# A change to a kernel

A Trainium2 kernel in raw Bass. Each change is traced through the code before it is run; then its result is given, and at the end why.

## The inputs

From the reference program:

~~~python
D_MODEL = 1024
BATCH = 1
SEQ = 256
DEPTH = 2
N_A = DEPTH // 2
N_B = DEPTH - N_A
HEAD_DIM = 64
CHUNK = 128
N_SG = 12
SG_WIDTH = N_SG * HEAD_DIM
DIL_PAIRS = ((128, 1), (512, 4), (2048, 16))
HEADS_PER_DIL = 4
N_DIL_HEADS = HEADS_PER_DIL * len(DIL_PAIRS)
DIL_Q_WIDTH = N_DIL_HEADS * HEAD_DIM
DIL_OUT_WIDTH = HEADS_PER_DIL * HEAD_DIM
N_MEM = 256
MEM_HEADS = 4
MEM_WIDTH = MEM_HEADS * HEAD_DIM
N_EXPERTS = 16
N_EXPERT_GROUPS = 4
EXPERTS_PER_GROUP = N_EXPERTS // N_EXPERT_GROUPS
TOP_K = 2
D_EXPERT = 1024
MOE_BLOCK = 128
ALPHA = (2 * DEPTH) ** 0.25
BETA = (8 * DEPTH) ** -0.25
LN_EPS = 1e-5
ATT_SCALE = 1.0 / math.sqrt(HEAD_DIM)
DEPTH_2 = 1
GRID_W = 64
MEM_LEN = 256
N_BRANCHES = 3
RET_HEADS = 4
RET_QK_DIM = 128
RET_V_DIM = 256
RET_CHUNK = 128
ROPE_BASE = 10000.0
NA_HEADS = 8
NA_HEAD_DIM = 64
NA_ROWS = 8
NA_COLS = 16
XA_HEADS = 4
XA_HEAD_DIM = 128
MOE_GROUPS = 4
MOE_EXPERTS_PER_GROUP = 4
MOE_TOP_K = 2
MOE_D_FF = 512
RMS_EPS = 1e-6
GN_EPS = 1e-5
def setup_inputs(seed=0):
    out = dict(first_inputs(seed))
    for name, value in second_inputs(seed + 1).items():
        if name != "x":
            out[name + "_2"] = value
    return out
def setup_inputs(seed=0):
    import zlib
    import numpy as np
    out = dict(_drawn_inputs(seed))
    spreads = {}
    factors = {'sg_ln_g': 8.0,
     'sg_ln_b': 2.734,
     'ret_norm_gain_2': 37.502,
     'na_rpb_2': 21.359,
     'g_mem_2': 8.0,
     'b_router_expert_2': 64.0,
     'g_final_2': 8.733,
     'g_ffn_2': 6.824,
     'b_router_group_2': 7.82}
    for name, (base, spread) in spreads.items():
        noise = np.random.default_rng([zlib.crc32(name.encode()), seed]).standard_normal(out[name].shape)
        drawn = base * np.exp(spread * noise) if base else spread * noise
        out[name] = jnp.asarray(drawn.astype(out[name].dtype))
    for name, factor in factors.items():
        out[name] = (out[name] * factor).astype(out[name].dtype)
    return out
~~~

## The kernel

This version passes the check below. Parts that the changes do not touch are left out, as marked.

~~~python
import math
import numpy as np
import concourse.bass as bass
from concourse import mybir
from concourse.alu_op_type import AluOpType as ALU
F32 = mybir.dt.float32
I32 = mybir.dt.int32
ACT = mybir.ActivationFunctionType
AX = mybir.AxisListType
P = 128
T, D = 256, 1024
TC, DC = T // P, D // P
DEPTH = 2
ALPHA = (2 * DEPTH) ** 0.25
LN_EPS, GN_EPS, RMS_EPS = 1e-5, 1e-5, 1e-6
HD = 64
# ... lines 17 to 20 left out
DIL_HEADS = 4
N_EXP, N_GRP, PER_GRP = 16, 4, 4
RET_HEADS, RET_QK, RET_V = 4, 128, 256
NA_HEADS, NA_ROWS, NA_COLS, GRID_W = 8, 8, 16, 64
XA_HEADS = 4
BIG = 1e30
RING = 6
# ... lines 28 to 35 left out
C_IDENT, C_FLIP, C_BEFORE, C_ONES, C_IOTA = 0, 128, 256, 384, 512
C_EARLIER, C_NAMASK, C_MHALF, C_ALPHA = 640, 656, 720, 728
C_N = 856
def constants():
# ... lines 40 to 62 left out
    half = RET_QK // 2
# ... lines 64 to 66 left out
    return {
        "const": c,
        "dist": np.ascontiguousarray(dist.astype(np.float32)),
        "later": np.ascontiguousarray(np.concatenate([fwd, bwd] + rope, 1).astype(np.float32)),
    }
SLOPES = [float(np.float32(2.0) ** np.float32(-8.0 * k / 12)) for k in range(1, 13)]
W_N = 15616
L0 = dict(memN=8960, memT=0, sgw=4096, swT=5632, u=7424, gv=8960, qmT=10496, oT=2048, p=11008, pT=12032, bs=14336)
# ... lines 75 to 81 stand in the diff
NA = dict(qT=3072, kT=6144, v=2048, gate=4096, p=11264, oT=7168, pT=0)
RET = dict(q=0, k=1024, qT=2048, kT=3072, v=4096, rg=6144, D=8192, sd=10240, tmp=11264, y=0, yT=4096, gate=2048)
W_AB, W_ROPE = 14336, 15360
# ... lines 85 to 89 left out
MOE = dict(h=0, silu=512, y=1024, hT=1536, pick=2048, pickg=2304, pickT=2560, acc=4224)
NORM_ORDER = ["gv", "ln1_0", "ln2_0", "mem", "ln1_1", "ln2_1", "mix", "gn", "ffn", "final"]
NORM_AT = {name: 2 * (n + 1) for n, name in enumerate(NORM_ORDER)}
def build(nc, a, out):
    from contextlib import ExitStack
    with ExitStack() as ctx:
# ... lines 96 to 99 left out
        xT = sb("xT", [P, DC, T])
        xe = xT[:].rearrange("p c t -> p (c t)").rearrange("p (b c s) -> p b c s", b=2, c=DC)
        mkv = sb("mkv", [P, DEPTH, 2, 512])
        prm = sb("prm", [P, 2, 2, D])
        con = sb("con", [P, C_N])
# ... lines 105 to 110 stand in the diff
        br2 = sb("br2", [P, TC, 20])
        dec = sb("dec", [P, 8])
        stats = sb("stats", [P, 8, 6])
        mv8 = sb("mv8", [P, 8, 2])
        var8 = sb("var8", [P, 8])
        rstd = sb("rstd", [P, 8])
# ... lines 117 to 129 left out
        psum_all = ctx.enter_context(nc.psum_tensor("psum", [P, 8, 512], F32))
        psum = [psum_all[:, i, :] for i in range(8)]
        RB = {"v": psum[0:4], "a": psum[4:8]}
        sems = {}
        def S(name):
            if name not in sems:
                sems[name] = ctx.enter_context(nc.semaphore(name))
            return sems[name]
        def W(at, *shape):
            n = int(np.prod(shape))
            ap = work[:, at:at + n]
            if len(shape) == 1:
                return ap
            names = "abc"[:len(shape)]
            return ap.rearrange(f"p ({' '.join(names)}) -> p {' '.join(names)}", **dict(zip(names, shape)))
        ident = con[:, C_IDENT:C_IDENT + P]
        flip = con[:, C_FLIP:C_FLIP + P]
        before = con[:, C_BEFORE:C_BEFORE + P]
# ... lines 148 to 181 left out
        class Attention:
# ... lines 183 to 201 left out
            def tiles(self, n):
# ... lines 203 to 209 left out
            def out(self, n):
                return self.out0 + n // 2 + 1
        att_0 = Attention(MEM_HEADS, HD, [L0["p"], L0["p"] + 512], [L0["pT"] + 512 * k for k in range(4)])
        att_m = Attention(MEM_HEADS, HD, L1_MEM["p"], L1_MEM["pT"])
        att_d = Attention(DIL_HEADS, HD, L1_DIL["p"], L1_DIL["pT"], order=(1, 0), sources=3)
        att_x = Attention(XA_HEADS, P, [XA["p"], XA["p"] + 512], [XA["pT"] + 512 * k for k in range(4)])
        att_n = Attention(NA_HEADS, HD, [NA["p"], NA["p"] + 512], [NA["pT"] + 512 * k for k in range(4)])
        def plus(a, b):
            return a + b if not isinstance(a, int) else b + a
        class Pass:
# ... lines 220 to 247 left out
            def sem(self, name):
                return S(("more_" if self.more else "moe_") + name)
# ... lines 250 to 263 left out
            def there(self, i, B):
                return self.sem("piece%d" % self.place[i]), plus(16 * (i // RAW + 1), B["piece"]) if self.more else self.landed[i]
# ... lines 266 to 291 left out
        def _(pe):
# ... lines 293 to 295 left out
            def bank(r, product=None, by=None):
                j = taken[r]
                taken[r] += 1
                if j >= BANKS:
                    pe.wait_ge(*emptied[r][j - BANKS])
                if by is None:
                    key = product + "_" + r
                    made[key] = made.get(key, 0) + 1
                    by = (S(key), made[key])
                emptied[r].append(by)
                return RB[r][j % BANKS]
            def full(r, ins):
                ins.then_inc(S(r + "_full"), 1)
                return (S(r + "_full"), taken[r])
            def wait_made(product):
                for r in "va":
                    if product + "_" + r in made:
                        pe.wait_ge(S(product + "_" + r), made[product + "_" + r])
# ... lines 314 to 321 stand in the diff
                        pe.wait_ge(S(loaded[t]), 16)
                    if norm is not None:
# ... lines 324 to 332 stand in the diff
                    ins = pe.matmul(b[:, cols_at[0]:cols_at[1]], lhsT=lhsT(c), rhs=rhs(c), start=(c == 0), stop=(c == k - 1))
                return ins
            def nat(w, act, k, n, r, product, pack=False):
                if not pack:
                    for t in range(TC):
                        done = tile(w, act, k, n, t, r, product)
                    return done
                b = bank(r, product)
# ... lines 341 to 350 left out
            def two_turned(w, act, k, j, r, product):
                b = bank(r, product)
                for cc in range(2):
                    f = (2 * j + cc) * P
                    ins = gemm(b, (cc * T, (cc + 1) * T), lambda c: w[:, c, f:f + P], lambda c: act[:, c, :], k)
                return full(r, ins)
            def as_cols(n, at=0, width=512):
                return chunk(n)[:, at:at + 8 * width].rearrange("p (c n) -> p c n", c=8)
            def as_rows(n):
                return chunk(n).rearrange("p (c n) -> p c n", c=4)
            def scores(A, n, q, keys, bias=None):
                t, heads = A.pairs[n]
                width = A.width(n)
                for first in range(0, A.sources, A.together(n)):
                    banks = []
# ... lines 366 to 388 left out
            def values(A, n, v):
                pe.wait_ge(S("att_pT_a"), max(A.upto[n], A.upto[n + 1]))
                b = bank("v", by=(S("att_o"), A.out(n)))
                for m in (n, n + 1):
                    t, heads = A.pairs[m]
                    pT, tiles = A.pT(m), A.tiles(m)
# ... lines 395 to 429 left out
            def keep(k, last):
                acc = W(MOE["acc"], TC, 2, 512)
# ... lines 432 to 440 left out
            def experts(ph, p, first, end, closing=False):
                sem, B = ph.sem, ph.base(p)
                g_bank, u_bank, y_bank, m_bank = psum[4:8]
                h, y, hT = W(MOE["h"], 512), W(MOE["y"], 512), W(MOE["hT"], 4, 2, CAP)
                pick, pickg, pickT = W(MOE["pick"], TC, P), W(MOE["pickg"], TC, P), W(MOE["pickT"], TC, P)
                F = ph.cols
                halves = range(DC // 2), range(DC // 2, DC)
                def gather(g, half, to):
                    pe.wait_ge(sem("pick"), plus(4 * (g + 1), B["pick"]))
                    for c in range(4):
                        at = (4 * half + c) * P
                        for t in range(TC):
                            ins = pe.matmul(to[:, c * P:(c + 1) * P], lhsT=x[:, t, at:at + P], rhs=pick[:, t, :],
                                            start=(t == 0), stop=(t == TC - 1))
                    ins.then_inc(sem("gathered"), 1)
                def piece(matrix, e, q):
                    i = ph.at(matrix, e, q)
                    pe.wait_ge(*ph.there(i, B))
# ... lines 459 to 463 left out
                def up(matrix, to, e, chunks):
                    per = PIECE // ph.width
                    for c in chunks:
                        q, b = divmod(c, per)
                        if b == 0:
                            piece(matrix, e, q)
                        w = ph.room(ph.at(matrix, e, q))[:, b * ph.width:(b + 1) * ph.width]
                        lhsT = xe[:, e // 2 % 2, c, e % 2 * CAP:(e % 2 + 1) * CAP]
                        ins = in_halves(to, F, lhsT, w, c == 0, c == DC - 1)
                        if b == per - 1:
                            ins.then_inc(sem("used"), 1)
                def down(e):
                    for c in range(2 * F // P):
# ... lines 477 to 479 left out
                        if b == 2 and ph.at("down", e, q) == ph.pieces - 1 and not ph.more:
                            pe.wait_ge(sem("tail"), 16 + B["tail"])
# ... lines 482 to 485 left out
                def scatter(e):
                    pe.wait_ge(sem("y"), plus(e + 1, B["y"]))
                    pe.wait_ge(sem("pickT"), plus(e + 1, B["pickT"]))
                    for t in range(TC):
                        for half in range(2):
                            rows_h = slice(half * CAP, (half + 1) * CAP)
                            ins = pe.matmul(psum[2 * t + half], lhsT=pickT[rows_h, t, :], rhs=y[rows_h, :],
                                            start=(e == 0 and not ph.more), stop=(e == N_EXP - 1 and closing))
                            if e == N_EXP - 1 and closing:
                                ins.then_inc(sem("scattered"), 1)
                def turn_h(e):
                    pe.wait_ge(sem("h"), plus(e + 1, B["h"]))
                    for c in range(F // P):
                        ins = pe.transpose(y_bank[:, c * P:(c + 1) * P], h[:, c * P:(c + 1) * P], ident)
# ... lines 500 to 532 stand in the diff
                    down(e)
                if end == N_EXP:
                    scatter(N_EXP - 1)
            def expert_layer(k):
# ... lines 537 to 540 left out
                early = N_EXP - LAST[k]
# ... lines 542 to 566 left out
            wait_made("memT")
            memT = W(L0["memT"], DC, T)
# ... lines 569 to 577 left out
            def mem_parts(qT, l):
                mk = mkv[:, l, 0, :].rearrange("p (c m) -> p c m", c=2)
# ... lines 580 to 586 left out
            wait_made("qm")
            wait_made("mkv")
# ... lines 589 to 614 left out
            pe.wait_ge(S("norm"), NORM_AT["gv"])
# ... lines 616 to 625 left out
            pe.wait_ge(S("att_o"), att_0.out(2))
            oT = W(L0["oT"], 2, T)
            pe.wait_ge(S("con_in"), 16)
            freed[n], freed[n + 1] = by_tiles([as_cols(n), as_cols(n + 1)], lambda c: xT[:, c, :] if c < 6 else oT[:, c - 6, :], DC, "z"); n += 2
            turn(x, DC, "xT", "ln1_0", between=lambda: turned(as_cols(n, 0, 256), memT, DC, 2, "a", "mkv"))
            pe.wait_ge(S("wr_in"), 16)
            route(wr, 16, 1, lambda: nat(as_cols(n, 2048, 256), memT, DC, 256, "a", "mkv", pack=True))
# ... lines 633 to 643 stand in the diff
            scores(att_m, 0, q, keys)
            w = as_cols(n)
            two_turned(w, xT, DC, 0, "a", "qkv")
            scores(att_m, 1, q, keys)
            turn_weights(att_m, 0)
            freed[n] = two_turned(w, xT, DC, 1, "a", "qkv"); n += 1
            scores(att_m, 2, q, keys)
            turn_weights(att_m, 1)
            w = as_cols(n)
            two_turned(w, xT, DC, 0, "a", "qkv")
            scores(att_m, 3, q, keys)
            values(att_m, 0, v)
            turn_weights(att_m, 2)
            freed[n] = two_turned(w, xT, DC, 1, "a", "qkv"); n += 1
# ... lines 658 to 663 stand in the diff
                return qT[head(hh), hh // 2, t * P:(t + 1) * P]
            def dil_k(h, g):
                hh = g * DIL_HEADS + h
# ... lines 667 to 680 left out
            scores(att_d, 3, dil_q, dil_k)
            turn_weights(att_d, 2)
            wait_made("qkv")
            values(att_d, 0, dil_v)
            turn_weights(att_d, 3)
            values(att_d, 2, dil_v)
            pe.wait_ge(S("att_o"), att_d.out(2))
# ... lines 688 to 696 stand in the diff
            expert_layer(1)
            n += phases[1].chunks
            freed[n] = nat(as_cols(n), memT, DC, 512, "a", "xa"); n += 1
            turn(W(XA["H"], TC, D), DC, "xT", "mix")
            wait_made("xT")
            freed[n] = turned(as_cols(n), xT, DC, 4, "a", "xa"); n += 1
            wait_made("xa")
            qT, kT, mv2 = W(XA["qT"], 4, T), mk2, W(XA["mv"], TC, 512)
# ... lines 705 to 738 left out
            pe.wait_ge(S("att_o"), att_x.out(2))
# ... lines 740 to 787 left out
            pe.wait_ge(S("att_o"), att_n.out(6))
# ... lines 789 to 831 left out
        def _(act):
            took = [0]
            counted = {}
            def bank():
                took[0] += 1
                act.wait_ge(S("a_full"), took[0])
                return RB["a"][(took[0] - 1) % BANKS]
# ... lines 839 to 842 left out
            def empty(dst, product, func=ACT.Copy, n=512, scale=None):
                b = bank()
                src = b[:, 0:n]
                if len(dst.shape) == 3:
                    src = src.rearrange("p (a b) -> p a b", a=dst.shape[1])
                kw = {} if scale is None else {"scale": scale}
                act.activation(dst, src, func, **kw).then_inc(S(product + "_a"), 1)
            def turn(dst, tiles, product, between=None):
                for job in range(1, tiles // 2, 2):
                    t, j = divmod(job, tiles // 4)
                    if t > 0 and between is not None:
                        between()
                    empty(dst[:, 4 * j:4 * j + 4, t * P:(t + 1) * P], product)
# ... lines 856 to 861 left out
            def weights(A, n):
                for a_ in range(2):
                    I = A.task(n, a_)
                    act.wait_ge(S("att_nm"), I + 1)
                    p = A.p(n)[:, a_, :]
                    src = A.bank[n, a_][:, 0:T] if A.sources == 1 else p
                    act.activation(p, src, ACT.Exp, bias=att_mx[:, I:I + 1], scale=-1.0,
                                   accum_out=att_sum[:, I:I + 1]).then_inc(S("att_p"), 1)
            def turn_weights(A, n):
                if n >= len(A.pT_at):
                    act.wait_ge(S("att_o"), A.out(n - len(A.pT_at)))
# ... lines 873 to 877 left out
            def routed(k):
                act.wait_ge(S("logit_max"), k)
                e, lgt, nm, sm = rt[:, 1, :], rt[:, 0, :], rsm[:, 0, :], rsm[:, 1, :]
                if k < 3:
                    for c in range(TC):
                        act.activation(e[:, c * 16:(c + 1) * 16], lgt[:, c * 16:(c + 1) * 16], ACT.Exp, bias=nm[:, c:c + 1],
                                       accum_out=sm[:, c:c + 1]).then_inc(S("logit_exp"), 1)
                else:
                    act.activation(rt[:, 3, :], rt[:, 2, :], ACT.Exp).then_inc(S("logit_exp"), 1)
                    act.activation(rsm[:, 3, :], rsm[:, 2, :], ACT.Exp).then_inc(S("logit_exp"), 1)
            def experts(ph, p, first, end):
# ... lines 889 to 895 stand in the diff
                def gate(e):
                    act.wait_ge(sem("used"), plus(ph.at("gate", e, ph.nq - 1) + 1, B["used"]))
                    if e > 0:
                        act.wait_ge(sem("h"), plus(e, B["h"]))
                    act.activation(silu[:, 0:F], g_bank[:, 0:F], ACT.Silu).then_inc(sem("silu"), 1)
# ... lines 901 to 914 stand in the diff
                    act.copy(y, y_bank).then_inc(sem("y"), 1)
            def expert_layer(k):
                early = N_EXP - LAST[k]
# ... lines 918 to 920 left out
                with act.If(fills > CAP):
                    experts(phases[k], None, early, N_EXP)
                    extras[k].again(act, experts)
                with act.Else():
# ... lines 925 to 931 stand in the diff
            gv, u = W(L0["gv"], TC, SGW), W(L0["u"], 6, T)
            empty(W(L0["qmT"], 2, T), "qm", scale=-HD ** -0.5)
            empty(gv[:, :, 512:SGW], "gv", ACT.Gelu)
# ... lines 935 to 947 left out
            turn(xT, DC, "xT", between=lambda: empty(mkv[:, 1, 0, :], "mkv"))
            routed(1)
            empty(mkv[:, 1, 1, :], "mkv")
            expert_layer(0)
            turn(xT, DC, "xT")
# ... lines 953 to 958 stand in the diff
            turn_weights(att_m, 0)
            empty(qT[:, 2:4, :], "qkv", scale=-HD ** -0.5)
            weights(att_m, 2)
            turn_weights(att_m, 1)
            empty(kT[:, 0:2, :], "qkv")
            weights(att_m, 3)
            turn_weights(att_m, 2)
# ... lines 966 to 971 stand in the diff
            turn_weights(att_d, 0)
            empty(v[:, 0, 0:512], "qkv")
            weights(att_d, 2)
            turn_weights(att_d, 1)
            empty(v[:, 1, 0:512], "qkv")
# ... lines 977 to 996 stand in the diff
            empty(qT[:, 0:2, :], "xa", scale=-P ** -0.5)
            empty(qT[:, 2:4, :], "xa", scale=-P ** -0.5)
            gate = W(XA["gate"], TC, D)
# ... lines 1000 to 1053 left out
            turn(W(RET["qT"], 4, T), 4, "rqk")
            turn(W(RET["kT"], 4, T), 4, "rqk")
            for h in range(RET_HEADS):
                empty(y[:, :, h * RET_V:(h + 1) * RET_V], "ret_y")
            gate = W(RET["gate"], TC, D)
            for half in range(2):
                nat(gate[:, :, half * 512:(half + 1) * 512], 512, "gate", ACT.Sigmoid)
            turn(W(RET["yT"], DC, T), DC, "oT")
# ... lines 1062 to 1068 stand in the diff
            for c in range(TC):
                for half in range(2):
                    act.wait_ge(phases[2].sem("scattered"), 4 * 2 + 2 * c + half + 1)
                    act.activation(W(MOE["acc"], TC, 2, 512)[:, c, half, :], psum[2 * c + half], ACT.Square,
                                   accum_out=att_sum[:, 2 * c + half:2 * c + half + 1]).then_inc(S("squared"), 1)
        @block.vector
        def _(dve):
            took = [0]
            counted = {"dve_step": 0, "centered": 0, "squared": 0, "rstd": 0, "att": 0, "sc": 0}
            def bank():
                took[0] += 1
                dve.wait_ge(S("v_full"), took[0])
                return RB["v"][(took[0] - 1) % BANKS]
# ... lines 1082 to 1090 left out
            def empty(dst, product, n=512):
                b = bank()
                src = b[:, 0:n]
                if len(dst.shape) == 3:
                    src = src.rearrange("p (a b) -> p a b", a=dst.shape[1])
                dve.tensor_copy(dst, src).then_inc(S(product + "_v"), 1)
            def turn(dst, tiles, product):
                for job in range(0, tiles // 2, 2):
                    t, j = divmod(job, tiles // 4)
                    empty(dst[:, 4 * j:4 * j + 4, t * P:(t + 1) * P], product)
# ... lines 1101 to 1103 left out
            def variance(at, var, eps, scale=None):
                if scale is None:
                    dve.tensor_scalar(var8[:, at], var, eps, None, ALU.add).then_inc(S("var"), 1)
                else:
                    dve.tensor_scalar(var8[:, at], var, scale, eps, ALU.mult, ALU.add).then_inc(S("var"), 1)
            def wait_rstd():
                counted["rstd"] += 1
                dve.wait_ge(S("rstd"), counted["rstd"])
# ... lines 1112 to 1118 left out
            def to_rows(dst, src, scalar, param, op1):
                for half in range(2):
                    cs = slice(half * 512, (half + 1) * 512)
                    ins = dve.scalar_tensor_tensor(out=by_rows(dst[:, cs], ROWS), in0=in_order(src[:, cs], ROWS), scalar=scalar,
                                                   in1=in_order(param[:, cs], ROWS), op0=ALU.mult, op1=op1)
                    ins.then_inc(S("norm" if half else "dve_step"), 1)
                counted["dve_step"] += 1
            def layer_norm(src, dst, width, slot, params, measured=False, from_psum=False, tiles=range(TC), via=None):
                w = width // 2
                g, b = prm[:, slot, 0, 0:width], prm[:, slot, 1, 0:width]
                for c in tiles:
# ... lines 1130 to 1134 left out
                    if c == 0:
                        dve.wait_ge(S(f"prm{slot}_in"), params)
# ... lines 1137 to 1148 left out
                    if via is None:
                        dve.scalar_tensor_tensor(out=dst[:, c, :], in0=dst[:, c, :], scalar=rstd[:, c:c + 1], in1=b,
                                                 op0=ALU.mult, op1=ALU.add).then_inc(S("norm"), 1)
                    else:
                        to_rows(dst[:, c, :], via[:, c, :], rstd[:, c:c + 1], b, ALU.add)
            def halves(of, width):
                return lambda c, half: of[:, c, half * width // 2:(half + 1) * width // 2]
            def rms_norm(src, dst, g, ready=None, by_row=False):
                for c in range(TC):
                    counted["squared"] += 1
                    dve.wait_ge(S("squared"), counted["squared"])
                    variance(slice(c, c + 1), var8[:, c:c + 1], RMS_EPS, 1.0 / D)
                    wait_rstd()
# ... lines 1162 to 1170 stand in the diff
                if A.sources == 1:
                    src = [bank()[:, 0:T] for a_ in range(2)]
                else:
                    src = [A.p(n)[:, a_, :] for a_ in range(2)]
# ... lines 1175 to 1184 left out
                for a_ in range(2):
                    I = A.task(n, a_)
                    if A.sources > 1:
                        dve.wait_ge(S("att_sc"), A.scored[n, (A.sources - 1) // A.together(n) * A.together(n), a_])
                    dve.tensor_reduce(att_mx[:, I:I + 1], src[a_], AX.X, ALU.min).then_inc(S("att_nm"), 1)
            def normal(A, n):
                for a_ in range(2):
                    I = A.task(n, a_)
# ... lines 1193 to 1196 left out
            def output(dst):
                b = bank()
                src = b[:, 0:T] if len(dst.shape) == 2 else b[:].rearrange("p (a b) -> p a b", a=2)
                dve.tensor_copy(dst, src).then_inc(S("att_o"), 1)
# ... lines 1201 to 1234 left out
            acc = W(MOE["acc"], TC, D)
# ... lines 1236 to 1265 left out
            def route_2(k):
                b = bank()
                full = rt[:, 8:10, 0:20]
                dve.wait_ge(S("br2_in"), 64)
                dve.tensor_tensor(full, b[:, 0:40].rearrange("p (c e) -> p c e", c=TC), br2[:], ALU.add).then_inc(S("logits_read"), 1)
# ... lines 1271 to 1296 left out
            def experts(ph, p, first, end, count=None):
                sem, B = ph.sem, ph.base(p)
                F = ph.cols
                silu, h = W(MOE["silu"], 512), W(MOE["h"], 512)
                pick, pickg = W(MOE["pick"], TC, P), W(MOE["pickg"], TC, P)
                u_bank = psum[5]
                def mark(g):
                    if g > 0:
                        dve.wait_ge(sem("gathered"), plus(2 * g, B["gathered"]))
# ... lines 1306 to 1309 left out
                def mark_gated(e):
                    if e > 0:
                        dve.wait_ge(sem("pick_turned"), plus(e, B["pick_turned"]))
                    for c in range(TC):
                        dve.tensor_scalar(pickg[:, c, :], iota, ph.slots[:, c, e:e + 1], gates[:, c, e:e + 1],
                                          ALU.is_equal, ALU.mult).then_inc(sem("pickg"), 1)
                if ph.more:
                    dve.tensor_scalar(slot_more[:], slot_more[:], -float(CAP), None, ALU.add).then_inc(sem("shift"), 1)
                    dve.wait_ge(sem("shift"), plus(1, B["shift"]))
                if first == 0:
                    mark(0)
                    mark_gated(0)
                    if count is not None:
                        count()
                    mark(1)
                for e in range(first, end):
                    dve.wait_ge(sem("silu"), plus(e + 1, B["silu"]))
                    dve.wait_ge(sem("used"), plus(ph.at("up", e, ph.nq - 1) + 1, B["used"]))
                    j = F // P
# ... lines 1329 to 1335 stand in the diff
            def expert_layer(k, count):
                early = N_EXP - LAST[k]
                experts(phases[k], None, 0, early, count)
                dve.wait_ge(S("slots"), k + 1)
                fills = dve.value_load(fullest[0:1, 0:1])
                with dve.If(fills > CAP):
                    experts(phases[k], None, early, N_EXP)
# ... lines 1343 to 1383 left out
            def add_residual(scale, then=None):
                for t in range(TC):
                    for half in range(2):
                        b, xs = residual(half, t)
                        if scale == 1.0:
                            ins = dve.tensor_tensor(acc[:, t, half * 512:(half + 1) * 512], xs, b[:], ALU.add)
                        else:
                            ins = dve.scalar_tensor_tensor(out=xs, in0=xs, scalar=scale, in1=b[:], op0=ALU.mult, op1=ALU.add)
# ... lines 1392 to 1399 left out
            turn(xT, DC, "xT")
# ... lines 1401 to 1403 left out
            turn(xT, DC, "xT")
            oT = W(L1["oT"], 4, T)
            dist = W(L1["dist"], 3, TC * T).rearrange("p g (t k) -> p g t k", t=TC)
            def slopes(g, h):
# ... lines 1408 to 1413 stand in the diff
            normal(att_m, 2)
            peaks(att_m, 3)
            output(oT[:, 2, :])
# ... lines 1417 to 1419 left out
            peaks(att_d, 0, slopes, dist)
            normal(att_d, 0)
            peaks(att_d, 1, slopes, dist)
            normal(att_d, 1)
            peaks(att_d, 2, slopes, dist)
            normal(att_d, 2)
            peaks(att_d, 3, slopes, dist)
# ... lines 1427 to 1440 stand in the diff
            def join(gate_at):
                gate = W(gate_at, TC, D)
                joins[0] += 1
                dve.wait_ge(S("gate_a"), 4 * joins[0])
                for half in range(2):
                    for t in range(TC):
                        cs = slice(half * 512, (half + 1) * 512)
                        b = bank()
# ... lines 1449 to 1488 left out
            def rotate(name, t):
                dst = W(RET[name], TC, 512)
# ... lines 1491 to 1548 left out
            for n, (t, vs) in enumerate(cells):
                ins = dve.tensor_scalar(y[:, t, vs], y[:, t, vs], rstd[:, n:n + 1], None, ALU.mult)
                ins.then_inc(S("norm" if n % RET_HEADS == RET_HEADS - 1 else "dve_step"), 1)
                if n % RET_HEADS < RET_HEADS - 1:
                    counted["dve_step"] += 1
            turn(W(RET["yT"], DC, T), DC, "oT")
# ... lines 1555 to 1561 stand in the diff
            dve.wait_ge(S("prm0_in"), 112)
            for c in range(TC):
                counted["squared"] += 2
                dve.wait_ge(S("squared"), counted["squared"])
                step(dve.tensor_tensor(var8[:, c:c + 1], att_sum[:, 2 * c:2 * c + 1], att_sum[:, 2 * c + 1:2 * c + 2], ALU.add))
                variance(slice(c, c + 1), var8[:, c:c + 1], RMS_EPS, 1.0 / D)
                wait_rstd()
                for half in range(2):
                    cs = slice(half * 512, (half + 1) * 512)
                    ins = dve.scalar_tensor_tensor(out=x[:, c, cs], in0=psum[2 * c + half], scalar=rstd[:, c:c + 1], in1=prm[:, 0, 0, cs],
                                                   op0=ALU.mult, op1=ALU.mult)
                    ins.then_inc(S("norm" if half else "dve_step"), 1)
# ... lines 1574 to 1576 left out
        def _(pool):
# ... lines 1578 to 1591 left out
            def load(k):
                if k >= 2:
                    pool.wait_ge(S("norm"), NORM_AT[last_use[k - 2]])
                for which, width, src in loads[k]:
                    pool.dma_start(prm[:, k % 2, which, 0:width], bc(src)).then_inc(S(f"prm{k % 2}_in"), 16)
# ... lines 1597 to 1618 left out
            def root(name, n=1):
                for c in range(TC if n == 1 else 1):
                    done[0] += 1
                    pool.wait_ge(S("var"), done[0])
                    if name != NORM_ORDER[0]:
                        pool.wait_ge(S("norm"), NORM_AT[name] - 2 * TC + 1 + c if n == 1 else NORM_AT[name] - TC)
                    pool.tensor_tensor(rstd[:, c:c + n], var8[:, c:c + n], mhalf[:, 0:n], ALU.pow).then_inc(S("rstd"), 1)
            root("gv")
# ... lines 1627 to 1637 stand in the diff
            load(6)
            root("ln2_1")
            root("mix")
# ... lines 1641 to 1643 left out
            for r in range(2):
                for h in range(NA_HEADS):
                    src = bass.AP(rpb.tensor, (h * n_r + 5 - r) * n_c + NA_COLS - 1 - (GRID_W - 1),
                                  [[1, GRID_W], [n_c, 6], [1, GRID_W]])
                    pool.dma_start(table[r * GRID_W:(r + 1) * GRID_W, h], src).then_inc(S("rpb_in"), 16)
            pool.dma_start(W(W_AB, W_N - W_AB), a["later"]).then_inc(S("later_in"), 16)
# ... lines 1650 to 1658 left out
        def _(sp):
            sp.dma_start(ident, a["const"][:, C_IDENT:C_IDENT + P]).then_inc(S("ident_in"), 16)
            for t in range(TC):
                sp.dma_start(W(L0["memN"], TC, D)[:, t, :], a["mem"][0, t * P:(t + 1) * P, :]).then_inc(S(f"mem{t}_in"), 16)
            def fill(n, parts):
                if n >= RING:
                    sp.wait_ge(*freed[n - RING])
                for (at, src), sem in zip(parts, ("first_k_in", "first_v_in") if n == 0 else [f"slot{n % RING}"] * 2):
                    dst = ring[:, n % RING, at:at + src.shape[1] * src.shape[2]].rearrange("p (c n) -> p c n", c=src.shape[1])
                    sp.dma_start(dst, src).then_inc(S(sem), 16)
# ... lines 1669 to 1675 stand in the diff
                    i = ph.at(matrix, e, q)
                    if ph.last[i] >= 0:
                        sp.wait_ge(sem("used"), plus(ph.last[i] + 1, B["used"]))
                    elif ph.place[i] >= RING:
                        for cleared in clear[phases.index(ph), ph.place[i] - RING]:
                            sp.wait_ge(*cleared)
                    elif not ph.more:
                        sp.wait_ge(*freed[ph.n0 + ph.on_ring.index(i) - RING])
                    if matrix == "down":
                        src, j = ph.wd[e, q * 512:(q + 1) * 512, :], ph.cols // P
                    else:
                        n = P * PIECE // ph.width
                        src, j = (ph.wg if matrix == "gate" else ph.wu)[e, q * n:(q + 1) * n, :], 4
                    src = src.rearrange("(b p j) n -> p b (j n)", p=P, j=j)
                    if i < ph.pieces - 1 or ph.more:
                        dst = ph.room(i).rearrange("p (b n) -> p b n", b=src.shape[1])
                        sp.dma_start(dst, src).then_inc(sem("piece%d" % ph.place[i]), 16)
                    else:
                        for half, name in enumerate(("piece%d" % ph.place[i], "tail")):
                            part = src[:, half] if src.shape[1] > 1 else src[:, 0, half * 2048:(half + 1) * 2048]
                            sp.dma_start(ph.room(i)[:, half * 2048:(half + 1) * 2048], part).then_inc(sem(name), 16)
# ... lines 1697 to 1706 left out
                if ph.more:
                    sp.wait_ge(sem("used"), plus(ph.per["used"], B["used"]))
                    sp.sem_inc(sem("loaded"), 1)
# ... lines 1710 to 1727 left out
            for c in range(TC):
                sp.wait_ge(S("norm"), NORM_AT["final"] - TC + 1 + c)
# ... lines 1730 to 1750 left out
~~~

## The check

Each version is built for the chip and then run in the instruction-level simulator with its race detector on. The run must end, and the outputs must be finite and agree with the reference within bounds. A version can fail by a data race, a semaphore race, a deadlock, NaN or inf, wrong values, a read of memory that it has not written, or a refusal by the build. The simulator fills memory that was never written with NaN and refuses most reads of bytes that still belong to an earlier tile.

## Change 1, to the kernel above

~~~diff
--- before.py
+++ after.py
@@ -75,7 +75,7 @@
 L1 = dict(dist=8192, oT=1536, qT=2560, kT=4096, v=5632, qmT=7168)
 L1_MEM = dict(p=(13568, 14080), pT=(15104, 7680))
 L1_DIL = dict(p=(0, 9728), pT=(11264, 10496, 13568, 12800))
-W_MEM2 = 13568
+W_JUNK = (0, 11264)
 W_TAB = 8192
 W_COMB = 12288
 XA = dict(H=0, mv=2048, qT=3072, gate=4096, p=6144, oT=7168, pT=0)
@@ -105,6 +105,7 @@
         work = sb("work", [P, W_N])
         memT2 = mkv[:].rearrange("p l k (c t) -> p (l k c) t", t=T)
         mk2 = prm[:, 0, 1, :].rearrange("p (c t) -> p c t", t=T)
+        mem2 = [prm[:, 0, 1, :], mkv[:, 0].rearrange("p k n -> p (k n)")]
         wr = sb("wr", [P, DC, 16])
         wr2 = sb("wr2", [P, DC, 20])
         br = sb("br", [P, TC, 16])
@@ -314,8 +315,10 @@
             def chunk(n):
                 pe.wait_ge(S(f"slot{n % RING}"), landed[n])
                 return ring[:, n % RING, :]
-            def turn(src, tiles, product, norm=None, rings="va", loaded=None, between=None):
-                for t in range(TC):
+            def tile_of(src, t):
+                return src[t] if isinstance(src, list) else src[:, t, :]
+            def turn(src, tiles, product, norm=None, rings="va", loaded=None, between=None, which=range(TC), banks=None):
+                for t in which:
                     if t > 0 and between is not None:
                         between()
                     if loaded is not None:
@@ -324,9 +327,9 @@
                         pe.wait_ge(S("norm"), NORM_AT[norm] - TC + 1 + t)
                     for j in range(tiles // 4):
                         r = rings[(t * (tiles // 4) + j) % len(rings)]
-                        b = bank(r, product)
+                        b = bank(r, product) if banks is None else banks[r]
                         for c in range(4):
-                            ins = pe.transpose(b[:, c * P:(c + 1) * P], src[:, t, (4 * j + c) * P:(4 * j + c + 1) * P], ident)
+                            ins = pe.transpose(b[:, c * P:(c + 1) * P], tile_of(src, t)[:, (4 * j + c) * P:(4 * j + c + 1) * P], ident)
                         full(r, ins)
             def gemm(b, cols_at, lhsT, rhs, k):
                 for c in range(k):
@@ -500,33 +503,37 @@
                     ins.then_inc(sem("t_full"), 1)
                 def turn_pick(e):
                     pe.wait_ge(sem("pickg"), plus(2 * (e + 1), B["pickg"]))
-                    if e % 2 == 0 or e < N_EXP - 2:
-                        pe.wait_ge(sem("xe"), plus(min(N_EXP, e + 3), B["xe"]))
                     for t in range(TC):
-                        ins = pe.transpose(m_bank[:, t * P:(t + 1) * P], pickg[:, t, :], ident)
+                        ins = pe.transpose(u_bank[:, t * P:(t + 1) * P], pickg[:, t, :], ident)
                     ins.then_inc(sem("pick_turned"), 1)
+                def gather_next(e):
+                    g, half = (e + 3) // 2, (e + 1) % 2
+                    if g < N_EXP // 2:
+                        pe.wait_ge(sem("xe"), plus(2 * g + half, B["xe"]))
+                        gather(g, half, m_bank)
                 if first == 0:
                     gather(0, 0, m_bank)
                     gather(0, 1, y_bank)
-                    for half in range(2):
-                        pe.wait_ge(sem("xe"), plus(1 + half, B["xe"]))
-                        up("gate", g_bank, 0, halves[half])
+                    pe.wait_ge(sem("xe"), plus(1, B["xe"]))
+                    up("gate", g_bank, 0, halves[0])
+                    gather_next(-1)
+                    up("gate", g_bank, 0, halves[1])
                 for e in range(first, end):
-                    up("up", u_bank, e, halves[0])
+                    if e > 0:
+                        pe.wait_ge(sem("pickT"), plus(e, B["pickT"]))
+                    up("up", u_bank, e, range(DC))
+                    if e < N_EXP - 1:
+                        pe.wait_ge(sem("silu"), plus(e + 1, B["silu"]))
+                        up("gate", g_bank, e + 1, halves[0])
                     if e == 1 and not ph.more:
                         drain("v")
                     if e > 0:
                         scatter(e - 1)
                     if e == N_EXP - 1 and closing:
                         keep(phases.index(ph), False)
-                    if e < N_EXP - 2:
-                        gather(e // 2 + 1, e % 2, m_bank)
-                    up("up", u_bank, e, halves[1])
-                    if e < N_EXP - 1:
-                        pe.wait_ge(sem("silu"), plus(e + 1, B["silu"]))
-                        up("gate", g_bank, e + 1, halves[0])
                     turn_h(e)
                     turn_pick(e)
+                    gather_next(e)
                     if e < N_EXP - 1:
                         up("gate", g_bank, e + 1, halves[1])
                     pe.wait_ge(sem("hT"), plus(e + 1, B["hT"]))
@@ -633,11 +640,20 @@
             freed[n] = (S("a_full"), taken["a"]); n += 1
             expert_layer(0)
             n += phases[0].chunks
-            turn(x, DC, "xT", "ln2_0")
+            turn(x, DC, "xT", "ln2_0", which=[0])
             wait_made("xT")
+            later = {r: bank(r, "xT") for r in "va"}
+            b = bank("a", "qm")
+            w = as_cols(n)
+            for t in range(TC):
+                for cc in range(2):
+                    ins = gemm(b, (cc * T + t * P, cc * T + (t + 1) * P), lambda c: w[:, c, (2 + cc) * P:(3 + cc) * P],
+                               lambda c: xT[:, c, t * P:(t + 1) * P], DC)
+                if t == 0:
+                    turn(x, DC, "xT", "ln2_0", which=[1], banks=later)
+                    wait_made("xT")
+            full("a", ins)
             q, keys, v = mem_parts(W(L1["qmT"], 2, T), 1)
-            w = as_cols(n)
-            two_turned(w[:, :, 256:512], xT, DC, 0, "a", "qm")
             freed[n] = two_turned(w[:, :, 0:256], xT, DC, 0, "a", "qkv"); n += 1
             wait_made("qm")
             wait_made("mkv")
@@ -658,6 +674,7 @@
             turn_weights(att_m, 3)
             two_turned(as_cols(n, 0, 256), xT, DC, 0, "a", "qkv")
             values(att_m, 2, v)
+            turn(mem2, DC, "memT", "mem", rings="a")
             qT, kT, v = W(L1["qT"], 6, T), W(L1["kT"], 6, T), W(L1["v"], TC, SGW)
             def dil_q(h, t, g):
                 hh = g * DIL_HEADS + h
@@ -688,9 +705,8 @@
             oT = W(L1["oT"], 4, T)
             w = as_rows(n)
             _, freed[n] = by_tiles([w[:, :, half * 512:(half + 1) * 512] for half in range(2)], lambda c: oT[:, c, :], 4, "z"); n += 1
-            turn(W(W_MEM2, TC, D), DC, "memT", "mem", rings="a")
+            memT = memT2
             wait_made("memT")
-            memT = memT2
             turn(x, DC, "xT", "ln1_1", between=lambda: turned(as_cols(n)[:, :, 0:256], memT, DC, 2, "a", "xa"))
             route(wr, 16, 2, lambda: turned(as_cols(n)[:, :, 256:512], memT, DC, 2, "a", "xa"))
             freed[n] = (S("a_full"), taken["a"]); n += 1
@@ -889,7 +905,7 @@
                 sem, B = ph.sem, ph.base(p)
                 F = ph.cols
                 silu, y, hT, pickT = W(MOE["silu"], 512), W(MOE["y"], 512), W(MOE["hT"], 512), W(MOE["pickT"], T)
-                g_bank, y_bank, m_bank = psum[4], psum[6], psum[7]
+                g_bank, u_bank, y_bank, m_bank = psum[4:8]
                 def tokens(g, half, of):
                     act.wait_ge(sem("gathered"), plus(2 * g + half + 1, B["gathered"]))
                     act.copy(xe[:, g % 2, 4 * half:4 * half + 4, :], of.rearrange("p (c s) -> p c s", c=4)).then_inc(sem("xe"), 1)
@@ -901,14 +917,15 @@
                 if first == 0:
                     tokens(0, 0, m_bank)
                     tokens(0, 1, y_bank)
+                    tokens(1, 0, m_bank)
                     gate(0)
                 for e in range(first, end):
-                    if e < N_EXP - 2:
-                        tokens(e // 2 + 1, e % 2, m_bank)
                     act.wait_ge(sem("t_full"), plus(e + 1, B["t_full"]))
                     act.copy(hT[:, 0:F], y_bank[:, 0:F]).then_inc(sem("hT"), 1)
                     act.wait_ge(sem("pick_turned"), plus(e + 1, B["pick_turned"]))
-                    act.copy(pickT, m_bank[:, 0:T]).then_inc(sem("pickT"), 1)
+                    act.copy(pickT, u_bank[:, 0:T]).then_inc(sem("pickT"), 1)
+                    if e < N_EXP - 3:
+                        tokens((e + 3) // 2, (e + 1) % 2, m_bank)
                     if e < N_EXP - 1:
                         gate(e + 1)
                     act.wait_ge(sem("used"), plus(ph.at("down", e, ph.nq - 1) + 1, B["used"]))
@@ -925,7 +942,7 @@
                     extras[k].skip(act, "silu hT y pickT xe")
                     experts(phases[k], None, early, N_EXP)
             def square(src, junk, c):
-                act.activation(junk[:, c, :], src[:, c, :], ACT.Square, accum_out=var8[:, c:c + 1]).then_inc(S("squared"), 1)
+                act.activation(junk, src, ACT.Square, accum_out=var8[:, c:c + 1]).then_inc(S("squared"), 1)
             turn(W(L0["memT"], DC, T), DC, "memT")
             empty(mkv[:, 0, 1, :], "mkv")
             turn(xT, DC, "xT")
@@ -953,6 +970,9 @@
             qT, kT, v = W(L1["qT"], 6, T), W(L1["kT"], 6, T), W(L1["v"], TC, SGW)
             empty(W(L1["qmT"], 2, T), "qm", scale=-HD ** -0.5)
             empty(qT[:, 4:6, :], "qkv", scale=-HD ** -0.5)
+            act.wait_ge(S("mem2_in"), 16 * TC)
+            for c in range(TC):
+                square(mem2[c], W(W_JUNK[c], D), c)
             weights(att_m, 0)
             empty(qT[:, 0:2, :], "qkv", scale=-HD ** -0.5)
             weights(att_m, 1)
@@ -966,6 +986,10 @@
             empty(kT[:, 2:4, :], "qkv")
             turn_weights(att_m, 3)
             empty(kT[:, 4:6, :], "qkv")
+            act.wait_ge(S("a_full"), took[0] + 4)
+            for t in range(TC):
+                for j in range(0, DC, 4):
+                    empty(memT2[:, j:j + 4, t * P:(t + 1) * P], "memT")
             weights(att_d, 0)
             empty(v[:, :, 512:SGW], "qkv")
             weights(att_d, 1)
@@ -977,20 +1001,13 @@
             turn_weights(att_d, 2)
             weights(att_d, 3)
             turn_weights(att_d, 3)
-            act.wait_ge(S("mem2_in"), 16)
-            for c in range(TC):
-                square(W(W_MEM2, TC, D), xT[:].rearrange("p (c k) t -> p c (k t)", c=TC), c)
-            memT, mk = memT2, mk2
-            for t in range(TC):
-                for j in range(0, DC, 4):
-                    empty(memT[:, j:j + 4, t * P:(t + 1) * P], "memT")
-            turn(xT, DC, "xT", between=lambda: empty(mk[:, 0:2, :], "xa"))
+            turn(xT, DC, "xT", between=lambda: empty(mk2[:, 0:2, :], "xa"))
             routed(2)
-            empty(mk[:, 2:4, :], "xa")
+            empty(mk2[:, 2:4, :], "xa")
             expert_layer(1)
             for c in range(TC):
                 act.wait_ge(S("norm"), NORM_AT["ln2_1"] - TC + 1 + c)
-                square(x, W(XA["H"], TC, D), c)
+                square(x[:, c, :], W(XA["H"], TC, D)[:, c, :], c)
                 empty(W(XA["mv"], TC, 512)[:, c, :], "xa")
             turn(xT, DC, "xT")
             qT = W(XA["qT"], 4, T)
@@ -1062,7 +1079,7 @@
             turn(xT, DC, "xT")
             for c in range(TC):
                 act.wait_ge(S("z_v"), 4 * 2 + 2 * (c + 1))
-                square(W(MOE["acc"], TC, D), W(RET["y"], TC, D), c)
+                square(W(MOE["acc"], TC, D)[:, c, :], W(RET["y"], TC, D)[:, c, :], c)
             turn(xT, DC, "xT")
             routed(3)
             expert_layer(2)
@@ -1162,9 +1179,9 @@
                     if c == 0 and ready is not None:
                         dve.wait_ge(*ready)
                     if by_row:
-                        to_rows(dst[:, c, :], src[:, c, :], rstd[:, c:c + 1], g, ALU.mult)
+                        to_rows(dst(c), src(c), rstd[:, c:c + 1], g, ALU.mult)
                     else:
-                        dve.scalar_tensor_tensor(out=dst[:, c, :], in0=src[:, c, :], scalar=rstd[:, c:c + 1], in1=g,
+                        dve.scalar_tensor_tensor(out=dst(c), in0=src(c), scalar=rstd[:, c:c + 1], in1=g,
                                                  op0=ALU.mult, op1=ALU.mult).then_inc(S("norm"), 1)
             def peaks(A, n, slopes=None, dist=None):
                 t, heads = A.pairs[n]
@@ -1329,7 +1346,7 @@
                     dve.tensor_tensor(by_rows(h[:, 0:F], j), in_order(silu[:, 0:F], j), in_order(u_bank[:, 0:F], j), ALU.mult).then_inc(sem("h"), 1)
                     if e < N_EXP - 1:
                         mark_gated(e + 1)
-                    if e % 2 == 1 and e < N_EXP - 3:
+                    if e % 2 == 0 and e < N_EXP - 4:
                         mark(e // 2 + 2)
                 if end == N_EXP:
                     dve.wait_ge(sem("pick_turned"), plus(N_EXP, B["pick_turned"]))
@@ -1408,6 +1425,7 @@
                 return SLOPES[g * DIL_HEADS + h]
             peaks(att_m, 0)
             normal(att_m, 0)
+            rms_norm(mem2.__getitem__, mem2.__getitem__, prm[:, 0, 0, :], (S("prm0_in"), 80))
             peaks(att_m, 1)
             normal(att_m, 1)
             peaks(att_m, 2)
@@ -1427,14 +1445,12 @@
             normal(att_d, 3)
             output(oT[:, 0, :])
             output(oT[:, 1, :])
-            mem2 = W(W_MEM2, TC, D)
-            rms_norm(mem2, mem2, prm[:, 0, 0, :], (S("prm0_in"), 80))
             add_residual(ALPHA, lambda t: layer_norm(None, x, D, 1, 64, measured=True, tiles=[t], via=W(W_CENTERED, TC, D)))
             turn(xT, DC, "xT")
             count = route_1(2)
             expert_layer(1, count)
             layer_norm(summed(1), x, D, 1, 96, from_psum=True)
-            rms_norm(x, W(XA["H"], TC, D), prm[:, 0, 0, :], (S("prm0_in"), 96))
+            rms_norm(lambda c: x[:, c, :], lambda c: W(XA["H"], TC, D)[:, c, :], prm[:, 0, 0, :], (S("prm0_in"), 96))
             turn(xT, DC, "xT")
             comb = W(W_COMB, TC, D)
             joins = [0]
@@ -1555,7 +1571,7 @@
             join(RET["gate"])
             turn(xT, DC, "xT")
             add_residual(1.0)
-            rms_norm(acc, x, prm[:, 1, 1, :], by_row=True)
+            rms_norm(lambda c: acc[:, c, :], lambda c: x[:, c, :], prm[:, 1, 1, :], by_row=True)
             turn(xT, DC, "xT")
             count = route_2(3)
             expert_layer(2, count)
@@ -1627,11 +1643,11 @@
             load(2)
             root("ln1_0")
             root("ln2_0")
+            load(4)
+            for c in range(TC):
+                pool.dma_start(mem2[c], a["mem_2"][0, c * P:(c + 1) * P, :]).then_inc(S("mem2_in"), 16)
             pool.dma_start(W(L1["dist"], 3 * TC * T), a["dist"]).then_inc(S("dist_in"), 16)
             load(3)
-            load(4)
-            pool.wait_ge(S("att_o"), att_d.out(2))
-            pool.dma_start(W(W_MEM2, TC, D), a["mem_2"][0].rearrange("(c p) n -> p c n", p=P)).then_inc(S("mem2_in"), 16)
             root("mem")
             root("ln1_1")
             load(5)
@@ -1669,7 +1685,7 @@
             mixed = [(S("mix"), N_SG // 2), (S("att_o"), att_0.out(2))]
             attended = [(S("att_o"), att_d.out(2))]
             clear = {(0, 0): mixed, (0, 1): mixed, (0, 2): [(S("norm"), NORM_AT["ln1_0"])],
-                     (1, 0): attended, (1, 1): attended, (1, 2): [(S("norm"), NORM_AT["ln1_1"]), (S("memT_a"), 6)]}
+                     (1, 0): attended, (1, 1): attended, (1, 2): [(S("norm"), NORM_AT["ln1_1"])]}
             def expert_stream(ph, p, first=0, end=N_EXP):
                 sem, B = ph.sem, ph.base(p)
                 def load(matrix, e, q):
~~~

### Trace

1. Hunks in order.
- Constants: `W_MEM2` goes; `W_JUNK = (0, 11264)` gives two 1024-wide junk areas in `work`.
- Build: `mem2` is a list, `prm[:, 0, 1, :]` and `mkv[:, 0]` flattened to 1024.
- PE helpers: `turn` gains `which`, `banks` and list sources.
- PE experts: `turn_pick` goes to `u_bank` (psum[5]), gathers move to `gather_next`, `up` is unsplit, the `xe` waits move.
- PE after layer 0: x is turned half by half, with "qm" in four groups.
- PE: the turn of `mem2` moves to just after `values(att_m, 2, v)`.
- ACT experts: the order of `tokens` changes and pickT is read from `u_bank`.
- ACT: `square` takes plain operands; the mem squares and the memT empties move earlier.
- DVE: `rms_norm` takes callables; `mark` moves to even e; the mem norm comes after `normal(att_m, 0)`.
- Pool: `load(4)` and two mem DMAs come before dist and `load(3)`.
- SP: `clear[(1, 2)]` loses its memT_a wait.

2. Gather indices. `gather_next(e)` has 2g+half = e+3: e=-1 gives 2, e=0 gives 3, e=1 gives 4, e=12 gives 15; e=13 gives g=8 and is skipped. ACT does 0 and 1, `tokens(1, 0, m_bank)` = 2, then e+3 for `e < N_EXP - 3`, so 3 to 15. That is sixteen gathers and sixteen copies, as before, so pass bases stay right.

3. Is `m_bank` overwritten before it is copied? Gather k waits `xe` >= k, so copies 0..k-1 are finished. `turn_pick` no longer touches that bank. Closed by `pe.wait_ge(sem("xe"), plus(2 * g + half, B["xe"]))`.

4. Is xe overwritten while in use? Copy 4 (g=2, slot 0) replaces the tokens of experts 0 and 1. It waits for gathered 5, issued in PE trip 1 after `up("up", u_bank, 1, range(DC))`. Matmuls complete in program order (the Trainium skill, TensorE page), so slot 0 is idle. Copy 14 (e=11, g=7, slot 1) replaces experts 10 and 11, and up(11) precedes that gather. Copy 2 at the start writes slot 1 of `xT` after gathered 3, behind all older PE reads of xT.

5. Are xe reads preceded by their copies? Gate(2) half 0 in trip 1 needs copy 2 (xe 3), waited in `gather_next(0)`; its half 1 needs copy 3 (xe 4), waited in `gather_next(1)`. At the end, gate(14) half 0 needs copy 14 (xe 15), waited in `gather_next(12)`. Gate(14) half 1 needs copy 15 (xe 16), and `gather_next(13)` waits for nothing. Does anything order it? PE trip 13 waits silu >= 14. ACT trip 12 issues copy 15 and then `gate(13)`, whose completion is silu 14. The Trainium skill's PSUM page states that the ScalarE queue is strict FIFO. Inside the kernel the same reliance is visible in `to_rows`: the first half increments "dve_step", while the PE consumer waits only for "norm". Ordered, though through another semaphore.

6. `u_bank`. DVE reads it for h(e); `turn_h` waits h >= e+1 before `turn_pick(e)` writes it. ACT copies it to pickT, and the next up waits `pickT` >= e. No two engines meet in psum[5]. pickT itself is rewritten only after pick_turned e+1, behind scatter(e-1). For a second pass, scatter(15) has waited for pickT 16. The start flag of each up group clears the bits the transposes left.

7. `y_bank` and `g_bank`. turn_h(0) writes psum[6] after xe >= 2 was seen in `gather_next(-1)`; turn_h(e) follows scatter(e-1), which waits y >= e. Gate(e+1) starts after silu >= e+1. Pieces are consumed in the same order (up, gate of the next, down), so the "used" thresholds hold.

8. Deadlock in the MoE? Start: gather 2 needs pick 8, from `mark(1)`, which needs gathered 2; both are already issued. `count()` lies before mark(1), but its body is left out. Formerly gather 2 also came before h(0), and only the gate(0) tail and half an up separated the places; nothing printed makes count depend on them. Trip 0: DVE `mark(2)` waits gathered 4, from `gather_next(0)`, which needs h 1, pickg 2, xe 3 and pick 8, all earlier. Trip 1: gather 4 needs pick 12 = mark(2). Trip 10: mark(7) waits gathered 14, whose last is `gather_next(10)`; gather 14 comes at e=11. ACT trip e waits gathered e+4 before gate(e+1), and PE issues that gather before `down(e)` without needing that silu. No cycle.

9. Split turn of x. t=0 takes one v and one a bank, and `wait_made("xT")` waits for exactly those. `later` reserves one of each, then qm takes an a bank. Ring parity for t=1: (2+0)%2 is v and (2+1)%2 is a. a_full order is xT, xT, qm, matching ACT's `turn` then qm. The v bank is written only after norm 6, when DVE has finished with psum[2] and psum[3]. The qm bank is in psum[4:8], whose MoE readers were all awaited before scatter(15)'s matmuls. Four groups at columns cc*256+t*128 run one after another; each start clears bits, not data, so finished sums stay. t=1 evacuation touches xT columns 128..255, disjoint from the t=0 gemm's reads.

10. mem2 storage. `load(4)` waits for the last use of slot 0's params; `last_use` is left out, but the order and prm0_in 80 (32+32+16) place it at ln2_0, norm 6. Then the DMAs overwrite ln2_0's beta and layer 0's mkv. The latter was last read by att_0, before ln1_0. Layer 1 keys and values are in `mkv[:, 1]`, disjoint. ACT waits 32, the full count of both DMAs, so no partial completion passes.

11. Norm chain. ACT squares come before `weights(att_m, 0)`; DVE needs only squared 1 and 2 after normal(att_m, 0). Pool reaches root("mem") after dist and load(3), with the att_o wait gone. Norm order stays ln2_0 (6), mem (8), ln1_1 (10). var8 was last read by root ln2_0, before norm 6. In-place writes follow the square that reads the same tile.

12. Junk areas. 0..1023 held MOE h and silu, finished before norm 6. DIL p at 0 is written later, after the squares that DVE waited for. 11264..12287 misses L1 dist (8192..9727), qT, kT, v, qmT and L1_MEM's p and pT; DIL pT there is a later ACT write.

13. memT2 overwrites both mem2[1] and att_m's keys and values. PE fills four a banks after `values(att_m, 2, v)`; ACT waits `took[0] + 4` before the first empty. All four transpose jobs and the values matmuls are then done. Does filling four banks block? The fourth needs the bank of kT[:, 4:6] emptied, which ACT does just before this wait. PE's norm waits 7 and 8 depend only on DVE, Pool and early ACT. Banks t0j0, t0j1, t1j0, t1j1 match the empties.

14. mk2 shares `prm[:, 0, 1]` with mem2[0]; ACT writes it after those transposes. `wait_made("memT")` later covers a=6. For SP's room (1, 2), the memT_a wait guarded the old work copy; mem2 is no longer in `work`, and norm ln1_1 covers the centred data and attention. Use of `W_MEM2` or of ACT's old `memT` and `mk` names in left-out lines cannot be checked.

15. Weighing: no fault follows from the printed lines. The riskiest access is gate(14)'s read of copy 15 with no xe 16 wait; it is closed by ACT issuing `gate(e + 1)` after `tokens(...)` and PE's `pe.wait_ge(sem("silu"), plus(e + 1, B["silu"]))`. Next is memT2 over live data, closed by `act.wait_ge(S("a_full"), took[0] + 4)`. The forecast is a pass, with residual doubt about hidden regions of `work`.

Verdict before the run: it passes the check (chance of passing: 80 in 100).

### Result

The version passed the check. It also gave the right result on a Trainium2 chip.

## Why change 1 passed

A near version failed with a semaphore race:

~~~text
SemaphoreRace: Activation (I-11023) waits for semaphore $199 mem2_in >= 16, which can be met by Pool (I-14522) (incremented it to 16) and also by Pool (I-14523) (incremented it to 32): on hardware the wait may pass after either.
~~~

From that version to this one:

~~~diff
--- before.py
+++ after.py
@@ -76,5 +76,5 @@
 L1_MEM = dict(p=(13568, 14080), pT=(15104, 7680))
 L1_DIL = dict(p=(0, 9728), pT=(11264, 10496, 13568, 12800))
-W_JUNK = 0
+W_JUNK = (0, 11264)
 W_TAB = 8192
 W_COMB = 12288
@@ -971,7 +971,7 @@
             empty(W(L1["qmT"], 2, T), "qm", scale=-HD ** -0.5)
             empty(qT[:, 4:6, :], "qkv", scale=-HD ** -0.5)
+            act.wait_ge(S("mem2_in"), 16 * TC)
             for c in range(TC):
-                act.wait_ge(S("mem2_in"), 16 * (c + 1))
-                square(mem2[c], W(W_JUNK, D), c)
+                square(mem2[c], W(W_JUNK[c], D), c)
             weights(att_m, 0)
             empty(qT[:, 0:2, :], "qkv", scale=-HD ** -0.5)
~~~

The place most easily broken is ACT's first read of `mem2`. Pool issues one DMA for each of two tiles, `pool.dma_start(mem2[c], ...)`, and both add 16 to `mem2_in`. Nothing orders their completion. ACT waits once, `act.wait_ge(S("mem2_in"), 16 * TC)`, so the threshold is 32. Only both full increments reach it, and either order is then harmless.

The near version waited `16 * (c + 1)` inside the loop. At c = 0 that is >= 16, which the message says can be met by either Pool instruction (I-14522 or I-14523). `square(mem2[0], ...)` could then start while tile 0 was still landing. The rule comes from the message. The Trainium skill's DMA page supports it: two DMAs in flight on one semaphore can fill a partial count between them, and the writes of two DMAs are not ordered. No chip run of the near version is shown. The same diff also splits `W_JUNK` into two areas, but the message names only the wait.

The other moved access, the `memT2` copies over `mkv` (which holds `mem2[1]` and `att_m`'s keys and values), is held by `act.wait_ge(S("a_full"), took[0] + 4)`. All four transpose jobs, and the earlier `values(att_m, 2, v)`, come before that count.

The trace in hindsight. Step 10 decided it: ACT waits 32, "the full count of both DMAs", which is what the near version lacked. Recounts agree: gathers e+3 end at 15, mark(7) needs gathered 14, memT_a is 2 + 4 = 6.

Step 5 is the thinnest. It orders copy 15 through silu 14 by a strict FIFO queue. The passes show no fault there.

Steps 8, 9, 10 and 14 lean on left-out lines: `count`, the ring positions, `last_use`, and remaining uses of old names. The pass settles the last for the build, and shows no deadlock.

To carry over. When one load is split into several DMAs on one semaphore and nothing orders them, check that the consumer waits for the sum of all increments, or that each DMA has its own semaphore; a per-tile threshold on the shared one does not name which tile has landed.
